# A change to a kernel

A Trainium2 kernel in raw Bass. Each change is traced through the code before it is run; then its result is given, and at the end why.

## The inputs

From the reference program:

~~~python
D_MODEL = 1024
BATCH = 1
SEQ = 512
DEPTH = 2
N_A_LAYERS = DEPTH // 2
N_B_LAYERS = DEPTH - N_A_LAYERS
N_HEADS = 8
A_HEAD_DIM = 64
A_QK_WIDTH = N_HEADS * 2 * A_HEAD_DIM
A_V_WIDTH = N_HEADS * 2 * A_HEAD_DIM
B_GROUPS = ((128, 1), (512, 4), (2048, 16))
B_NUM_GROUPS = len(B_GROUPS)
B_HEAD_DIM = 64
B_QK_WIDTH = B_NUM_GROUPS * N_HEADS * B_HEAD_DIM
B_OUT_WIDTH = N_HEADS * B_HEAD_DIM
Q_BLOCK = 128
REL_BUCKETS = 32
REL_MAX_EXACT = 16
REL_MAX_DIST = 2048
MOE_GROUPS = 4
MOE_EXPERTS_PER_GROUP = 8
MOE_EXPERTS = MOE_GROUPS * MOE_EXPERTS_PER_GROUP
MOE_TOP_K = 2
MOE_HIDDEN = 512
MOE_BLOCK = 128
EPS = 1e-6
kernel_name = 'hybrid_yoco_diffattn_dilated_hmoe'
_drawn_inputs = setup_inputs
def setup_inputs(seed: int = 0) -> dict:
    key = jax.random.key(seed)
    ks = jax.random.split(key, 28)
    D = D_MODEL
    def nrm(k, shape, scale):
        return jax.random.normal(k, shape, jnp.float32) * scale
    def gain(k, shape):
        return 1.0 + 0.02 * jax.random.normal(k, shape, jnp.float32)
    return {
        'x': nrm(ks[0], (BATCH, SEQ, D), 1.0),
        'c': nrm(ks[1], (BATCH, D), 1.0),
        'rel_bias': nrm(ks[2], (REL_BUCKETS, N_HEADS), 0.5),
        'ada_w': nrm(ks[3], (DEPTH, D, 6 * D), 0.02),
        'ada_b': nrm(ks[4], (DEPTH, 6 * D), 0.02),
        'norm_attn': gain(ks[5], (DEPTH, D)),
        'norm_ffn': gain(ks[6], (DEPTH, D)),
        'a_w_qkv': nrm(ks[7], (N_A_LAYERS, D, 2 * A_QK_WIDTH + A_V_WIDTH), D ** -0.5),
        'a_q_norm': gain(ks[8], (N_A_LAYERS, A_HEAD_DIM)),
        'a_k_norm': gain(ks[9], (N_A_LAYERS, A_HEAD_DIM)),
        'a_lambda': nrm(ks[10], (N_A_LAYERS, 4, A_HEAD_DIM), 0.1),
        'a_subln': gain(ks[11], (N_A_LAYERS, 2 * A_HEAD_DIM)),
        'a_w_o': nrm(ks[12], (N_A_LAYERS, A_V_WIDTH, D), A_V_WIDTH ** -0.5),
        'kv_norm': gain(ks[13], (D,)),
        'kv_ada_w': nrm(ks[14], (D, 2 * D), 0.02),
        'kv_ada_b': nrm(ks[15], (2 * D,), 0.02),
        'kv_w': nrm(ks[16], (D, 2 * B_QK_WIDTH), D ** -0.5),
        'kv_k_norm': gain(ks[17], (B_NUM_GROUPS, B_HEAD_DIM)),
        'b_w_q': nrm(ks[18], (N_B_LAYERS, D, B_QK_WIDTH), D ** -0.5),
        'b_q_norm': gain(ks[19], (N_B_LAYERS, B_NUM_GROUPS, B_HEAD_DIM)),
        'b_w_o': nrm(ks[20], (N_B_LAYERS, B_OUT_WIDTH, D), B_OUT_WIDTH ** -0.5),
        'moe_w_group': nrm(ks[21], (DEPTH, D, MOE_GROUPS), D ** -0.5),
        'moe_b_group': nrm(ks[22], (DEPTH, MOE_GROUPS), 0.01),
        'moe_w_expert': nrm(ks[23], (DEPTH, D, MOE_EXPERTS), D ** -0.5),
        'moe_b_expert': nrm(ks[24], (DEPTH, MOE_EXPERTS), 0.01),
        'moe_w_gate': nrm(ks[25], (DEPTH, MOE_EXPERTS, D, MOE_HIDDEN), D ** -0.5),
        'moe_w_up': nrm(ks[26], (DEPTH, MOE_EXPERTS, D, MOE_HIDDEN), D ** -0.5),
        'moe_w_down': nrm(ks[27], (DEPTH, MOE_EXPERTS, MOE_HIDDEN, D), MOE_HIDDEN ** -0.5),
    }
def setup_inputs(seed=0):
    import zlib
    import numpy as np
    out = dict(_drawn_inputs(seed))
    spreads = {}
    factors = {'norm_attn': 7.802,
     'a_q_norm': 8.0,
     'a_k_norm': 6.35,
     'a_subln': 3.907,
     'kv_norm': 8.0,
     'kv_ada_b': 6.49,
     'kv_k_norm': 8.0,
     'b_q_norm': 8.0,
     'moe_b_group': 3.868,
     'moe_b_expert': 5.536}
    for name, (base, spread) in spreads.items():
        noise = np.random.default_rng([zlib.crc32(name.encode()), seed]).standard_normal(out[name].shape)
        drawn = base * np.exp(spread * noise) if base else spread * noise
        out[name] = jnp.asarray(drawn.astype(out[name].dtype))
    for name, factor in factors.items():
        out[name] = (out[name] * factor).astype(out[name].dtype)
    return out
~~~

## The kernel

This version passes the check below. Parts that the changes do not touch are left out, as marked.

~~~python
import math
from contextlib import ExitStack
import numpy as np
import concourse.bass as bass
from concourse import mybir
F32 = mybir.dt.float32
I32 = mybir.dt.int32
ALU = mybir.AluOpType
ACT = mybir.ActivationFunctionType
AX = mybir.AxisListType
ds = bass.ds
P = 128
D = 1024
S = 512
LAYERS = 2
KC = D // P
TC = S // P
H = 8
DH = 64
GROUPS = 3
BUCKETS, MAX_EXACT, MAX_DIST = 32, 16, 2048
NG, PER_G, E, HID = 4, 8, 32, 512
NR = NG + E
EPS = 1e-6
LAM_INIT = 0.8 - 0.6 * math.exp(-0.3 * 0)
NEG = -1e30
RING = 6
HALF = 512
UNUSED = 4096
FDIST = S + P
FALL = FDIST + 2 * P
C_ID, C_TRI, C_ONE = 0, 128, 256
C_IE, C_IG, C_AID, C_IOTA = 384, 416, 420, 428
C_KEY, C_THR, C_NUM, C_MEAN, C_EPS, C_32 = 556, 588, 610, 642, 770, 771
C_END = 772
M_BAND, M_SAME, M_FLIP, M_END = 0, 128, 256, 384
V_C, V_NA, V_NF, V_KN, V_KAB = 0, 8, 24, 40, 48
V_QG, V_KG, V_SUB, V_BQ, V_BK = 64, 65, 66, 67, 70
V_END = 73
N_MOD = 12 + 4 + 12
MOE_BLOCKS = 3 * E
FIXED = 2
WIDE = 10
NB = WIDE + (E - WIDE) // 2
COLS = [0, 1] + [c for i in range(FIXED, WIDE) for c in (i, WIDE + i - FIXED)] + list(range(2 * WIDE - FIXED, NB))
HP = P // 2
OV_ROUNDS = 4
def halves(p):
    return 1 if COLS[p] < WIDE else 2
def rank_of(p, half):
    return COLS[p] if COLS[p] < WIDE else WIDE + 2 * (COLS[p] - WIDE) + half
def moe_order():
    def gate_up(p):
        return [(p, kind, half) for kind in "gu" for half in range(halves(p))]
    order = gate_up(0)
    for p in range(NB):
        if p + 1 < NB:
            order += gate_up(p + 1)
        order += [(p, "d", half) for half in range(halves(p))]
    return order
MOE_ORDER = moe_order()
MOE_AT = {b: n for n, b in enumerate(MOE_ORDER)}
UNITS0, STEPS0 = 24, 20
SEGMENTS = [[(0, 3)], [(0, 2), (0, 0)], [(0, 1), (1, 1)], [(1, 2), (1, 0)], [(1, 3)]]
STEP_AT = {6 * p + at: 5 * p + i for p in range(4) for i, at in enumerate((3, 4, 6, 7, 8))}
N_MOD0 = 20
N_HALF = 2 * (N_MOD - N_MOD0)
ON_POOL = [5, 8, 10, 12, 14, 16]
ON_DVE = [i for i in range(4, N_MOD0) if i not in ON_POOL]
SUM_AT = dict(zip((0, 1, 2, 5, 8, 11, 14, 17, 20, 23), ON_DVE))
REDUCE_AT = {at + 1: [i] for at, i in SUM_AT.items()}
for at, i in zip((4, 7, 8, 10, 13, 16), ON_POOL):
    REDUCE_AT[at] = REDUCE_AT.get(at, []) + [i]
REDUCED = [i for at in sorted(REDUCE_AT) for i in REDUCE_AT[at]]
HALVES_AT = [[i for i in range(N_HALF) if i * 3 // 4 == u] for u in range(12)]
def segments(x):
    out, at = [], 0
    for half, c in SEGMENTS[x % 5]:
        out.append((2 * (x // 5) + half, c, at, (c + 1) * P))
        at += (c + 1) * P
    return out
# ... lines 82 to 98 left out
ORDER, SLOT = block_order()
AT = {b: n for n, b in enumerate(ORDER)}
DMAS = [{"kq": 2, "half": 0}.get(kind, 1) for kind, _, _ in ORDER]
ARRIVED = [16 * sum(DMAS[i] for i in range(n + 1) if SLOT[i] == SLOT[n]) for n in range(len(ORDER))]
PREVIOUS = [max([i for i in range(n) if SLOT[i] == SLOT[n]], default=None) for n in range(len(ORDER))]
def bucket_table():
    dist = np.concatenate([(S - 1) - np.arange(FDIST), 4 * (P - 1 - np.arange(2 * P))])
    n = np.maximum(dist, 0)
    nf = np.maximum(n, 1).astype(np.float32)
    large = MAX_EXACT + (np.log(nf / MAX_EXACT) / math.log(MAX_DIST / MAX_EXACT)
                         * (BUCKETS - MAX_EXACT)).astype(np.int32)
    bucket = np.where(n < MAX_EXACT, n, np.minimum(large, BUCKETS - 1))
    out = np.zeros((BUCKETS + 1, FALL), np.float32)
    out[bucket, np.arange(FALL)] = (dist >= 0)
    out[BUCKETS] = (dist < 0)
    return out
def constants():
# ... lines 116 to 127 left out
    c[:, C_MEAN:C_MEAN + P] = (p // DH == np.arange(P)[None, :] // DH) / DH
    c[:, C_EPS] = EPS
    c[:, C_32] = 1 / 32
    m = np.zeros((P, M_END), np.float32)
# ... lines 132 to 137 left out
    def __init__(self, eng, sem):
        self.eng, self.sem, self.base, self.n, self.it, self.per = eng, sem, 0, 0, 0, 0
    def __call__(self, ins):
        ins.then_inc(self.sem, 1)
        self.n += 1
        self.eng.wait_ge(self.sem, self.it * self.per + (self.base + self.n))
    def enter(self, it, per):
        self.base, self.n, self.it, self.per = self.base + self.n, 0, it, per
    def leave(self, times):
        assert self.n == self.per, (self.n, self.per)
        self.base, self.n, self.it, self.per = self.base + self.per * times, 0, 0, 0
class Signal:
    def __init__(self, sem, base):
        self.sem, self.base = sem, base
    def __call__(self, value):
        return self.sem, value + self.base
def program(nc, t, const, masks, buckets, out):
    with ExitStack() as ctx:
        def sb(name, shape, dt=F32):
            return ctx.enter_context(nc.sbuf_tensor(name, shape, dt))
        def sem(name):
            return ctx.enter_context(nc.semaphore(name))
        def dram(name, shape, dt=F32):
            return nc.dram_tensor(name, shape, dt, kind="Internal").ap()
        ring = sb("ring", [P, RING, KC * HALF])
        X = sb("X", [P, TC * D])
        XN = sb("XN", [P, TC * D])
        HT = sb("HT", [P, KC * S])
        T = sb("T", [P, H * S])
        V = sb("V", [P, TC * GROUPS * HALF])
        W = sb("W", [P, 3840])
        C = sb("C", [P, C_END])
# ... lines 170 to 187 left out
        psum = ctx.enter_context(nc.psum_tensor("psum", [P, 8 * 512], F32))
        bank = [psum[:, 512 * i:512 * (i + 1)] for i in range(8)]
# ... lines 190 to 209 left out
        fb_out, hank_in = sem("fb_out"), sem("hank_in")
        dve_s, act_s, pool_s = sem("dve_step"), sem("act_step"), sem("pool_step")
        out_done = sem("out_done")
        counts = dict(
            ss_ready=TC, rms_arg=TC, rms_root=TC, xn_ready=TC, xt_pe=KC, ht_ready=KC,
            proj_pe=UNITS0, proj_free=UNITS0, sq_ready=16, ms_pe=16, q_root=16, qk_pe=0, qk_t=0,
            s_pe=STEPS0, added=STEPS0, logits=STEPS0, exps=STEPS0, probs=STEPS0, pt_pe=STEPS0, pt=STEPS0,
            o_pe=STEPS0, o_out=STEPS0, sub_arg=4, sub_root=4, sub_ready=4, ot_pe=H, ot_ready=H,
# ... lines 218 to 228 left out
        HTQ, HTP = (ring[:, i, :].rearrange("p (k s) -> p k s", k=KC) for i in (3, 4))
        work = ring[:, 4:6, :].rearrange("p a n -> p (a n)")
        N_TILES, N_STEPS = 24, 16
        SQ = [W[:, 2048 + S * i:2048 + S * (i + 1)] for i in range(2)]
        RS = W[:, 3072:3072 + S]
        PT = [[W[:, 1024 * i + S * hd:1024 * i + S * (hd + 1)] for hd in range(2)] for i in range(2)]
        PB = [work[:, 6144 + 1024 * i:6144 + 1024 * (i + 1)].rearrange("p (h c n) -> p h c n", h=2, c=2) for i in range(2)]
        NM, SM = (W[:, 3584 + 64 * i:3648 + 64 * i].rearrange("p (q h) -> p q h", h=H) for i in range(2))
        OU = XN[:, :].rearrange("p (k t n) -> p k t n", k=2, t=4)
# ... lines 238 to 240 left out
        ACC = [W[:, 2560 + HALF * i:2560 + HALF * (i + 1)] for i in range(2)]
# ... lines 242 to 246 left out
        HALF_ACC = [W[:, 2048 + 256 * i:2304 + 256 * i] for i in range(2)]
        def tile0(p, head, kind):
            at = 512 * ((4 * p + 2 * head + kind) % 8)
            return X[:, at:at + 512]
        stat_pe, w_arg, w_exp, share, share_pe, o_t = (sem("stat_pe"), sem("w_arg"), sem("w_exp"), sem("share"),
                                                       sem("share_pe"), sem("o_t"))
        def kq_tile(n):
            at = 512 * (n % 12)
            return work[:, at:at + 512]
        def by_residue(a):
            return a.rearrange("p (r n) -> p n r", r=4)
        def in_order(a):
            return a.rearrange("p (n r) -> p r n", r=4)
        def residues(a):
            return a.rearrange("p (r n) -> p r n", r=4)
# ... lines 262 to 269 left out
        def slot(n):
            return ring[:, SLOT[n], :]
        half_in = [sem(f"half_in{i}") for i in range(2)]
        def half_slot(i):
            return ring[:, 5, 2048 * (i % 2):2048 * (i % 2 + 1)].rearrange("p (k n) -> p k n", k=KC)
        def slot3(n, k=KC):
            return slot(n).rearrange("p (k m) -> p k m", k=k)
        def arrived(eng, n):
            eng.wait_ge(w_in[SLOT[n]], ARRIVED[n])
        def expert_weights(l, e):
            g = t["moe_w_gate"][l, ds(e, 1)].rearrange("o (k p) n -> p (o k) n", p=P)
            u = t["moe_w_up"][l, ds(e, 1)].rearrange("o (k p) n -> p (o k) n", p=P)
            d = t["moe_w_down"][l, ds(e, 1)].rearrange("o (k p) n -> p (o k) n", p=P)
            return g, u, d
# ... lines 284 to 312 left out
            def slot_free(n):
                if PREVIOUS[n] is not None:
                    used(PREVIOUS[n])
            def load(n, src, k=KC):
                slot_free(n)
                sp.dma_start(slot3(n, k), src).then_inc(w_in[SLOT[n]], 16)
            def columns(w, b):
                return w[:, b * HALF:(b + 1) * HALF].rearrange("(k p) n -> p k n", p=P)
# ... lines 321 to 403 left out
                def gate_diag(to, cols):
                    pool.tensor_tensor(to.rearrange("p (k n) -> p k n", k=KC), ident.unsqueeze(1).broadcast_to([P, KC, P]),
                                       cols.unsqueeze(2).broadcast_to([P, KC, P]), ALU.mult).then_inc(s["diag"].sem, 1)
# ... lines 407 to 443 left out
                def gather(rows, b, signal):
                    pool.indirect_dma_start(V[:, b * D:(b + 1) * D], None, xn_d[l],
                                            bass.IndirectOffsetOnAxis(ap=rows, axis=0),
                                            bounds_check=last_token, oob_is_err=False).then_inc(signal, 16)
                def scatter(rows, b, signal):
                    pool.indirect_dma_start(ys_d[l], bass.IndirectOffsetOnAxis(ap=rows, axis=0),
                                            HT[:, b * D:(b + 1) * D], None,
                                            bounds_check=last_row, oob_is_err=False).then_inc(signal, 16)
                def column(p):
                    return slice(COLS[p], COLS[p] + 1)
# ... lines 454 to 468 left out
                    main_step, step = step, Steps(pool, o["step"].sem)
# ... lines 470 to 492 left out
        def _(act):
# ... lines 494 to 515 left out
            act.wait_ge(setup_dve, 3)
            act.activation(lamw[:, 2:4], lamw[:, 0:2], ACT.Exp).then_inc(setup_act, 1)
            for l in range(LAYERS):
                s, o = sm[l], ov[l]
                mod, scl = mods[l], scls[:, l]
                def root(arg, done, c):
                    act.wait_ge(*arg(c + 1))
                    act.activation(small[:, 8 + c:9 + c], small[:, 4 + c:5 + c], ACT.Sqrt).then_inc(done.sem, 1)
                for c in range(TC):
                    if l == 0 and c == 0:
# ... lines 526 to 535 left out
                if l == 0:
# ... lines 537 to 542 left out
                    for k in range(KC):
                        act.wait_ge(*s["xt_pe"](k + 1))
                        act.activation(ht3[:, k, :], bank[2 + k % 4], ACT.Identity,
                                       bias=mod[:, k:k + 1], scale=scl[:, 0, k:k + 1]).then_inc(s["ht_ready"].sem, 1)
                    def tile_square(n):
                        x = 4 * (n // 6) + (0, 1, None, None, 2, 3)[n % 6]
                        act.wait_ge(*s["proj_pe"](n + 1))
                        if x:
                            act.wait_ge(*s["ms_pe"](x))
                        act.activation(SQ0, bank[n % 2], ACT.Square).then_inc(s["sq_ready"].sem, 1)
                    def tile_root(n):
                        x = 4 * (n // 6) + (0, 1, None, None, 2, 3)[n % 6]
                        act.wait_ge(*s["ms_pe"](x + 1))
                        if n:
                            act.wait_ge(*s["proj_free"](n))
                        act.activation(RS0, bank[2], ACT.Sqrt, bias=C[:, C_EPS:C_EPS + 1]).then_inc(s["q_root"].sem, 1)
                    def step_exps(x):
                        act.wait_ge(*s["logits"](x + 1))
                        for j, (h, c, at, n) in enumerate(segments(x)):
                            for i in range(2):
                                total = S0[:, c, h:h + 1] if i == 0 else small2[:, j:j + 1]
                                ins = act.activation(P0[:, i, at:at + n], P0[:, i, at:at + n], ACT.Exp,
                                                     bias=small[:, 16 + 2 * j + i:17 + 2 * j + i], accum_out=total)
                        ins.then_inc(s["exps"].sem, 1)
                    def step_probs(x):
                        act.wait_ge(*s["pt_pe"](x + 1))
                        act.wait_ge(*s["o_pe"](x))
                        act.activation(PT0, bank[5], ACT.Identity).then_inc(s["pt"].sem, 1)
                    def step_out(x):
                        act.wait_ge(*s["o_pe"](x + 1))
                        for j, (h, c, at, n) in enumerate(segments(x)):
                            act.activation(xn3[:, c, h * P:(h + 1) * P], bank[7][:, j * P:(j + 1) * P], ACT.Identity)
                            ins = act.activation(JUNK0, bank[7][:, j * P:(j + 1) * P], ACT.Square, accum_out=SSQ[:, c, h:h + 1])
                            if j == 0 and len(segments(x)) > 1:
                                step(ins)
                        ins.then_inc(s["o_out"].sem, 1)
                    def sub_root(p):
                        act.wait_ge(*s["sub_arg"](p + 1))
                        act.activation(small[:, 32:40], small[:, 24:32], ACT.Sqrt).then_inc(s["sub_root"].sem, 1)
                    def head_out(h):
                        act.wait_ge(*s["ot_pe"](h + 1))
                        act.activation(OT0[h], bank[(2, 2, 2, 2, 2, 2, 5, 7)[h]], ACT.Identity,
                                       scale=colV[:, V_SUB:V_SUB + 1]).then_inc(s["ot_ready"].sem, 1)
                    step = Steps(act, act_s)
                    for n in range(UNITS0 + 6):
                        if 1 <= n <= UNITS0 and (n - 1) % 6 not in (2, 3):
                            tile_root(n - 1)
                        if n < UNITS0 and n % 6 not in (2, 3):
                            tile_square(n)
                        if n == 1:
                            for h in range(H):
                                act.wait_ge(setup_pe, 4 + h)
                                act.activation(T3[:, h, :], bank[(5, 7)[h % 2]], ACT.Identity).then_inc(setup_act, 1)
                        if n >= 12 and n % 6 < 2:
                            head_out(2 * (n // 6 - 2) + n % 6)
                        if n - 2 in STEP_AT:
                            step_out(STEP_AT[n - 2])
                        if n - 1 in STEP_AT:
                            step_probs(STEP_AT[n - 1])
                        if n in STEP_AT:
                            step_exps(STEP_AT[n])
                        if n >= 11 and n % 6 == 5:
                            sub_root(n // 6 - 1)
                        if n == 28:
                            act.wait_ge(*s["gate_pe"](1))
                            for i in range(2):
                                act.activation(ga_row[0][:, HALF * i:HALF * (i + 1)], bank[3 + i], ACT.Identity).then_inc(
                                    s["gate_row"].sem, 1)
                    for h in (6, 7):
                        head_out(h)
                else:
                    for k in range(KC):
                        act.wait_ge(*s["xt_pe"](k + 1))
                        act.activation(ht3[:, k, :], bank[4 + k % 4], ACT.Identity, bias=kvm[:, k:k + 1],
                                       scale=scl[:, 2, k:k + 1]).then_inc(s["ht_ready"].sem, 1)
                    for k in range(KC):
                        act.wait_ge(*s["ht_ready"](k + 1))
                        act.activation(by_residue(HTP[:, k, :]), ht3[:, k, :].rearrange("p (n r) -> p n r", r=4),
                                       ACT.Identity).then_inc(htp, 1)
                    def tile_square(n):
                        act.wait_ge(*s["qk_pe"](n + 1))
                        if n >= 2:
                            act.wait_ge(*s["ms_pe"](n - 1))
                        act.activation(SQ[n % 2], bank[n % 2], ACT.Square).then_inc(s["sq_ready"].sem, 1)
                    def tile_root(n):
                        act.wait_ge(*s["ms_pe"](n + 1))
                        if n:
                            act.wait_ge(*s["qk_t"](n))
                        act.activation(RS, bank[2], ACT.Sqrt, bias=C[:, C_EPS:C_EPS + 1]).then_inc(s["q_root"].sem, 1)
                    def step_exps(x):
                        hp, i = divmod(x, 4)
                        act.wait_ge(*s["logits"](x + 1))
                        for hd in range(2):
                            for cc in range(2):
                                lo = P if i == 0 and cc == 0 else 0
                                q = 4 * (i // 2) + 2 * (i % 2) + cc
                                a = PB[x % 2][:, hd, cc, lo:]
                                ins = act.activation(a, a, ACT.Exp, bias=NM[:, q, 2 * hp + hd:2 * hp + hd + 1],
                                                     accum_out=SM[:, q, 2 * hp + hd:2 * hp + hd + 1])
                        ins.then_inc(s["exps"].sem, 1)
                    def step_probs(x):
                        lo = P if x % 4 == 0 else 0
                        act.wait_ge(*s["pt_pe"](x + 1))
                        if x >= 2:
                            act.wait_ge(*s["o_pe"](x - 1))
                        act.activation(PT[x % 2][0][:, lo:], bank[5][:, lo:], ACT.Identity).then_inc(turned[0].sem, 1)
                    def step_out(x):
                        hp, i = divmod(x, 4)
                        act.wait_ge(*s["o_pe"](x + 1))
                        to = OU[:, i // 2, hp, :]
                        act.activation(to if i == 1 else in_order(to), bank[7] if i == 1 else residues(bank[7]),
                                       ACT.Identity).then_inc(s["o_out"].sem, 1)
                    for n in range(N_TILES + 6):
                        if 1 <= n <= N_TILES:
                            tile_root(n - 1)
                        if n < N_TILES:
                            tile_square(n)
                        x = 4 * (n // 6 - 1)
                        if n >= 6:
                            at = n % 6
                            if at in (3, 5):
                                step_out(x + at - 2)
                            if 1 <= at <= 4:
                                step_probs(x + at - 1)
                            if at <= 3:
                                step_exps(x + at)
                    act.wait_ge(w_arg, 1)
                    act.activation(HT[0:H, 2048:3072], HT[0:H, 2048:3072], ACT.Exp).then_inc(w_exp, 1)
                if l == 1:
                    act.wait_ge(*s["gate_pe"](1))
                    for i in range(2):
                        act.activation(ga_row[1][:, HALF * i:HALF * (i + 1)], bank[6 + i], ACT.Identity).then_inc(
                            s["gate_row"].sem, 1)
                for c in range(TC):
                    act.wait_ge(*s["y_added"](TC + c + 1))
                    if c:
                        act.wait_ge(*s["ss2"](c))
                    act.activation(W[:, 1024:1024 + D], x3[:, c, :], ACT.Square,
                                   accum_out=small[:, c:c + 1]).then_inc(s["ss2"].sem, 1)
                    if c:
                        root(s["arg2"], s["root2"], c - 1)
                root(s["arg2"], s["root2"], TC - 1)
                for k in range(KC):
# ... lines 686 to 688 left out
                    act.activation(ht3[:, k, :], bank[4 + k % 4][:, :], ACT.Identity,
                                   bias=mod[:, 24 + k:25 + k], scale=scl[:, 1, k:k + 1]).then_inc(s["ht2"].sem, 1)
                act.wait_ge(*s["route_e"](1))
                act.activation(small2[:, 20:36], small2[:, 20:36], ACT.Exp).then_inc(s["route_e_done"].sem, 1)
                act.wait_ge(*s["route_e"](2))
                act.activation(small2[:, 36:40], small2[:, 36:40], ACT.Exp).then_inc(s["route_e_done"].sem, 1)
                act.wait_ge(*s["gate_pe"](2))
                for i in range(2):
# ... lines 697 to 702 left out
                def rows_t(e, b):
                    for r in range(2):
                        act.wait_ge(*s["xr_pe"](e * 2 + (r + 1)))
                        if r == 0 and e >= 2:
                            act.wait_ge(*s["gu_pe"](e * 2 - 2))
                        for q in range(4):
                            k = 4 * r + q
                            ins = act.activation(V[:, 2 * D + b * D + k * P:2 * D + b * D + (k + 1) * P],
                                                 bank[0][:, q * P:(q + 1) * P], ACT.Identity,
                                                 bias=mod[:, 24 + k:25 + k], scale=scl[:, 1, k:k + 1])
                        ins.then_inc(s["xr_t"].sem, 1)
                def silu(e, b):
                    act.wait_ge(*s["gu_pe"](e * 2 + 1))
                    if e >= 2:
                        act.wait_ge(*s["hid_pe"](e - 1))
                    act.activation(V[:, 4 * D + b * HALF:4 * D + (b + 1) * HALF], bank[2 + b][:, :],
                                   ACT.Silu).then_inc(s["silu"].sem, 1)
                def y_half(e, b):
                    act.wait_ge(*s["dn_pe"](e * 2 + 1))
                    if e >= 2:
                        act.wait_ge(*s["scat"][b](16 * (e // 2)))
                    act.activation(HT[:, b * D:b * D + HALF], bank[6][:, :], ACT.Identity).then_inc(s["y_evac"].sem, 1)
# ... lines 725 to 735 left out
                with act.If(most > 0):
                    for bb in range(OV_ROUNDS):
                        with act.Fori(0, E) as e:
                            u0 = bb * E
                            for r in range(2):
                                act.wait_ge(*o["xr_pe"](e * 2 + (2 * u0 + r + 1)))
                                for q in range(4):
                                    k = 4 * r + q
                                    ins = act.activation(V[:, 2 * D + k * P:2 * D + (k + 1) * P],
                                                         bank[0][:, q * P:(q + 1) * P], ACT.Identity,
                                                         bias=mod[:, 24 + k:25 + k], scale=scl[:, 1, k:k + 1])
                                ins.then_inc(o["xr_t"].sem, 1)
                            act.wait_ge(*o["gu_pe"](e * 2 + (2 * u0 + 1)))
# ... lines 749 to 752 left out
        def _(dve):
# ... lines 754 to 778 left out
            for l in range(LAYERS):
                s, o = sm[l], ov[l]
                mod, scl = mods[l], scls[:, l]
                def mean_square(sq, arg, c):
                    dve.wait_ge(*sq(c + 1))
                    dve.tensor_scalar(small[:, 4 + c:5 + c], small[:, c:c + 1], 1.0 / D, EPS, ALU.mult, ALU.add).then_inc(arg.sem, 1)
                def normalised(root, ready, c):
                    dve.wait_ge(*root(c + 1))
                    step(dve.reciprocal(small[:, 12 + c:13 + c], small[:, 8 + c:9 + c]))
                    dve.tensor_scalar(xn3[:, c, :], x3[:, c, :], small[:, 12 + c:13 + c], None, ALU.mult).then_inc(ready.sem, 1)
                def norm(sq, arg, root, ready):
                    for c in range(TC):
                        mean_square(sq, arg, c)
                        if c:
                            normalised(root, ready, c - 1)
                    normalised(root, ready, TC - 1)
                def scales(scl, which, at, gain):
                    return dve.scalar_tensor_tensor(scl[:, which, :], at, 1.0, colV[:, gain:gain + KC],
                                                    ALU.add, ALU.mult)
                def mod_sum_of(acc, w, signal):
                    step(dve.tensor_scalar(acc, w[:, 0, :], cact[:, 0:1], None, ALU.mult))
                    for k in range(1, KC):
                        ins = dve.scalar_tensor_tensor(acc, w[:, k, :], cact[:, k:k + 1], acc, ALU.mult, ALU.add)
                        if k < KC - 1:
                            step(ins)
                    ins.then_inc(signal, 1)
                def half_columns(i):
                    at = 4 * N_MOD0 + 2 * i
                    dve.wait_ge(mod_red, N_MOD0 + i + 1)
                    dve.tensor_tensor(modall[:, at:at + 2], bank[6][:, at:at + 2], colA[:, at - 16:at - 14], ALU.add).then_inc(mod_col, 1)
                def mod_columns(i):
                    dve.wait_ge(mod_red, i + 1 if i < 4 else 4 + REDUCED.index(i) + 1)
                    bias = (colA[:, 4 * i:4 * i + 4] if i < 12 else
                            colV[:, V_KAB + 4 * (i - 12):V_KAB + 4 * (i - 11)] if i < 16 else
                            colA[:, 48 + 4 * (i - 16):48 + 4 * (i - 15)])
                    dve.tensor_tensor(modall[:, 4 * i:4 * i + 4], bank[6][:, 4 * i:4 * i + 4], bias, ALU.add).then_inc(mod_col, 1)
                if l == 0:
                    norm(s["ss_ready"], s["rms_arg"], s["rms_root"], s["xn_ready"])
# ... lines 817 to 820 left out
                    def unit_out(n):
# ... lines 822 to 828 left out
                        else:
                            head, kind = j // 4, j % 2
                            dve.wait_ge(*s["q_root"](4 * p + 2 * head + kind + 1))
                            step(dve.reciprocal(RS0, RS0))
                            if p >= 2:
                                dve.wait_ge(*s["s_pe"](5 * (p - 1) - (2 if head == 0 else 0)))
# ... lines 835 to 837 left out
                    def step_mix(x):
                        segs = segments(x)
                        dve.wait_ge(*s["exps"](x + 1))
                        step(dve.reciprocal(small2[:, 4:4 + len(segs)], small2[:, 0:len(segs)]))
                        for j, (h, c, at, n) in enumerate(segs):
                            ins = dve.tensor_scalar(small2[:, 8 + j:9 + j], small2[:, 4 + j:5 + j], S0[:, c, h:h + 1], nlam[:, 0:1],
                                                    ALU.mult, ALU.mult)
                        step(ins)
                        for j, (h, c, at, n) in enumerate(segs):
                            ins = dve.scalar_tensor_tensor(P0[:, 0, at:at + n], P0[:, 1, at:at + n], small2[:, 8 + j:9 + j],
                                                           P0[:, 0, at:at + n], ALU.mult, ALU.add)
                        ins.then_inc(s["probs"].sem, 1)
# ... lines 850 to 865 left out
                    def sub_mean(p):
                        heads = slice(2 * p, 2 * p + 2)
                        t0, t1 = (a.rearrange("p (c h) -> p c h", c=TC) for a in (small2[:, 16:24], small[:, 24:32]))
                        dve.wait_ge(*s["o_out"](5 * p + 5))
                        step(dve.scalar_tensor_tensor(t0, S0[:, :, heads], EPS, S0[:, :, heads], ALU.mult, ALU.mult))
                        dve.scalar_tensor_tensor(t1, SSQ[:, :, heads], 1.0 / P, t0, ALU.mult, ALU.add).then_inc(s["sub_arg"].sem, 1)
                    def sub_norm(p):
                        dve.wait_ge(*s["sub_root"](p + 1))
                        step(dve.reciprocal(small2[:, 24:32], small[:, 32:40]))
                        v4 = xn3[:, :, 2 * P * p:2 * P * (p + 1)].rearrange("p c (h n) -> p c h n", h=2)
                        f = small2[:, 24:32].rearrange("p (c h) -> p c h", c=TC)
                        dve.tensor_tensor(v4, v4, f.unsqueeze(3).broadcast_to([P, TC, 2, P]), ALU.mult).then_inc(
                            s["sub_ready"].sem, 1)
                    for n in range(UNITS0 + 6):
                        if 1 <= n <= UNITS0:
                            unit_out(n - 1)
                        if n - 1 in STEP_AT:
                            step_mix(STEP_AT[n - 1])
                        if n >= 11 and n % 6 == 5:
                            sub_mean(n // 6 - 1)
                        for i in REDUCE_AT.get(n - 1, []):
                            mod_columns(i)
                        if n in SUM_AT:
                            i = SUM_AT[n]
                            m = ON_DVE.index(i)
                            arrived(dve, AT["mod", 0, i])
                            dve.wait_ge(mod_red, 4 if m == 0 else 4 + REDUCED.index(ON_DVE[m - 1]) + 1)
                            mod_sum_of(ACC[0], slot3(AT["mod", 0, i]), mod_sum)
                        if n in STEP_AT:
                            step_top(STEP_AT[n])
                        if n >= 11 and n % 6 == 5:
                            sub_norm(n // 6 - 1)
                        if n == 25:
                            dve.wait_ge(mod_col, N_MOD0)
                            scales(scl, 1, mod[:, 32:40], V_NF)
                            for which, at, gain in ((2, kvm[:, 8:16], V_KN), (0, mods[1][:, 8:16], V_NA + KC)):
                                ins = scales(scls[:, 1], which, at, gain)
                            ins.then_inc(mod_ready, 1)
                else:
                    for k in range(KC):
                        dve.wait_ge(*s["ht_ready"](k + 1))
                        dve.tensor_scalar(HTQ[:, k, :], bank[4 + k % 4], scl[:, 0, k:k + 1], mod[:, k:k + 1], ALU.mult, ALU.add).then_inc(q_ht, 1)
                    for u in range(GROUPS * TC):
                        g, c = divmod(u, TC)
                        dve.wait_ge(*s["proj_pe"](u + 1))
                        dve.tensor_copy(val[1][:, c, g * HALF:(g + 1) * HALF], bank[u % 4]).then_inc(s["proj_free"].sem, 1)
                        for i in HALVES_AT[u]:
                            dve.wait_ge(half_in[i % 2], 16 * (i // 2 + 1))
                            if i >= 2:
                                dve.wait_ge(mod_red, N_MOD0 + i - 1)
                            mod_sum_of(HALF_ACC[i % 2], half_slot(i), mod_sum)
                        if u:
                            for i in HALVES_AT[u - 1]:
                                half_columns(i)
                    for i in HALVES_AT[11]:
                        half_columns(i)
                    dve.wait_ge(mod_col, N_MOD0 + N_HALF)
                    scales(scl, 1, mod[:, 32:40], V_NF + KC).then_inc(mod_ready, 1)
                    def tile_norm(n):
                        g, kind = (n % 6) // 2, n % 2
                        gain = (V_BQ if kind else V_BK) + g
                        dve.wait_ge(*s["q_root"](n + 1))
                        step(dve.reciprocal(RS, RS))
                        if n >= 12:
                            dve.wait_ge(*s["s_pe"](4 * (n // 6 - 1)))
                        to, a, b = kq_tile(n), bank[n % 2], RS
                        if g:
                            to, a, b = by_residue(to), a.rearrange("p (n r) -> p n r", r=4), b.rearrange("p (n r) -> p n r", r=4)
                        dve.scalar_tensor_tensor(to, a, colV[:, gain:gain + 1], b, ALU.mult, ALU.mult).then_inc(s["qk_t"].sem, 1)
                    def step_probs(x):
                        lo = P if x % 4 == 0 else 0
                        dve.wait_ge(*s["pt_pe"](x + 1))
                        if x >= 2:
                            dve.wait_ge(*s["o_pe"](x - 1))
                        dve.tensor_copy(PT[x % 2][1][:, lo:], bank[6][:, lo:]).then_inc(turned[1].sem, 1)
                    def step_top(x):
                        hp, i = divmod(x, 4)
                        q = 4 * (i // 2) + 2 * (i % 2)
                        table = T3[:, 2 * hp:2 * hp + 2, 256:512] if i < 2 else T3[:, 2 * hp:2 * hp + 2, 0:256]
                        scores = psum[:, 3 * S:5 * S].rearrange("p (h c n) -> p h c n", h=2, c=2)
                        dve.wait_ge(*s["s_pe"](x + 1))
                        if x >= 2:
                            dve.wait_ge(*s["pt_pe"](x - 1))
                        if i == 0:
                            dve.tensor_tensor(PB[x % 2][:, :, 0, P:], scores[:, :, 0, P:], table[:, :, P:], ALU.add)
                            dve.tensor_tensor(PB[x % 2][:, :, 1, :], scores[:, :, 1, :], table, ALU.add).then_inc(s["added"].sem, 1)
                        else:
                            dve.tensor_tensor(PB[x % 2], scores, table.unsqueeze(2).broadcast_to([P, 2, 2, 256]),
                                              ALU.add).then_inc(s["added"].sem, 1)
                        dve.wait_ge(*s["added"](x + 1))
                        heads = slice(2 * hp, 2 * hp + 2)
                        if i == 0:
                            dve.tensor_reduce(NM[:, q, heads], PB[x % 2][:, :, 0, P:], AX.X, ALU.max, negate=True)
                            dve.tensor_reduce(NM[:, q + 1, heads], PB[x % 2][:, :, 1, :], AX.X, ALU.max,
                                              negate=True).then_inc(s["logits"].sem, 1)
                        else:
                            dve.tensor_reduce(NM[:, q:q + 2, heads].rearrange("p c h -> p h c"), PB[x % 2], AX.X, ALU.max,
                                              negate=True).then_inc(s["logits"].sem, 1)
                    for n in range(N_TILES + 6):
                        if 1 <= n <= N_TILES:
                            tile_norm(n - 1)
                        x = 4 * (n // 6 - 1)
                        if n >= 6:
                            at = n % 6
                            if 1 <= at <= 4:
                                step_probs(x + at - 1)
                            if at <= 3:
                                step_top(x + at)
                    picks = W[0:H, 2560:3072]
                    step(dve.tensor_copy(picks.rearrange("p (h n) -> p h n", h=H),
                                         ident[0:H, 0:H].unsqueeze(2).broadcast_to([H, H, DH])))
                    e0, e1, za, zb = (HT[0:H, 2048 + S * i:2048 + S * (i + 1)].rearrange("p (n r) -> p n r", r=4)
                                      for i in range(4))
                    nm0, sm0 = (bank[i][0:H].rearrange("p (n r) -> p n r", r=4) for i in (0, 2))
                    nm1, sm1 = (by_residue(bank[i][0:H]) for i in (1, 3))
                    dve.wait_ge(stat_pe, 1)
# ... lines 982 to 988 left out
                    step(dve.tensor_tensor(za, za, zb, ALU.add))
                    step(dve.reciprocal(za, za))
                    dve.tensor_tensor(e0, e0, za, ALU.mult)
                    dve.tensor_tensor(e1, e1, za, ALU.mult).then_inc(share, 1)
# ... lines 993 to 1012 left out
                A = 2 * TC
                LG = W[:, 0:TC * NR].rearrange("p (c n) -> p c n", c=TC)
                gl, el = LG[:, :, 0:NG], LG[:, :, NG:NR]
                EQ = W[:, 144:272].rearrange("p (c n) -> p c n", c=TC)
                EQG = W[:, 144:160].rearrange("p (c n) -> p c n", c=TC)
                OH = [W[:, 3072 + 128 * i:3200 + 128 * i].rearrange("p (c n) -> p c n", c=TC) for i in range(2)]
                OHS = W[:, 3072:3328].rearrange("p (a n) -> p a n", n=E)
                EM = W[:, 528:656].rearrange("p (c n) -> p c n", c=TC)
# ... lines 1021 to 1026 left out
                PR = W[:, 0:A * E].rearrange("p (a n) -> p a n", n=E)
                GE = W[:, 256:256 + A * (NB + 1)].rearrange("p (a n) -> p a n", n=NB + 1)
                OB = W[:, 432:432 + A * NB].rearrange("p (a n) -> p a n", n=NB)
                BIG = W[:, 1024:1024 + E * E].rearrange("p (i n) -> p i n", n=E)
# ... lines 1031 to 1037 left out
                def over(a, n):
                    return a.unsqueeze(2).broadcast_to([P, TC, n])
                def per_chunk(a, n):
                    return a.unsqueeze(1).broadcast_to([P, TC, n])
# ... lines 1042 to 1065 left out
                step(dve.tensor_reduce(gsum, eg, AX.X, ALU.add))
                step(dve.reciprocal(gw, gsum))
                dve.wait_ge(*s["route_e_done"](2))
                step(dve.tensor_scalar(den, e21, 1.0, None, ALU.add))
                step(dve.reciprocal(p1, den))
                step(dve.tensor_tensor(gates[:, 0, :], p1, gw, ALU.mult))
                step(dve.tensor_tensor(gates[:, 1, :], gates[:, 0, :], e21, ALU.mult))
                def across(a, n):
                    return a.unsqueeze(1).broadcast_to([P, n, E])
                def along(a, n):
                    return a.unsqueeze(2).broadcast_to([P, E, n])
# ... lines 1077 to 1105 left out
                def slot_table(value, n, to_dst, to_tok, signal, at):
                    dve.tensor_scalar(to_dst, value, float(UNUSED), None, ALU.add)
                    step(dve.tensor_scalar(W[:, at:at + n], value, float(UNUSED), None, ALU.add))
                    step(dve.tensor_scalar(W[:, at + E:at + E + n], W[:, at:at + n], float(S), float(-S), ALU.is_ge, ALU.mult))
                    dve.tensor_tensor(to_tok, W[:, at:at + n], W[:, at + E:at + E + n], ALU.add).then_inc(signal, 1)
# ... lines 1111 to 1122 left out
                    def every_head(a):
                        return a.unsqueeze(1).broadcast_to([P, H, P])
# ... lines 1125 to 1127 left out
                def hidden(e, b):
                    dve.wait_ge(*s["silu"](e + 1))
                    dve.wait_ge(*s["gu_pe"](e * 2 + 2))
                    at = V[:, 4 * D + b * HALF:4 * D + (b + 1) * HALF]
                    dve.tensor_tensor(at, at, bank[4 + b][:, :], ALU.mult).then_inc(s["hid"].sem, 1)
                def hidden_t(e, b):
                    dve.wait_ge(*s["hid_pe"](e + 1))
                    if e >= 2:
                        dve.wait_ge(*s["dn_pe"](e * 2 - 2))
                    dve.tensor_copy(V[:, 5 * D + b * HALF:5 * D + (b + 1) * HALF], bank[1][:, :]).then_inc(s["hid_t"].sem, 1)
                def y_half(e, b):
                    dve.wait_ge(*s["dn_pe"](e * 2 + 2))
                    dve.wait_ge(*s["y_evac"](e * 2 + 1))
                    if e >= 2:
                        dve.wait_ge(*s["scat"][b](16 * (e // 2)))
                    dve.tensor_copy(HT[:, b * D + HALF:(b + 1) * D], bank[7][:, :]).then_inc(s["y_evac"].sem, 1)
# ... lines 1144 to 1203 left out
        def _(pe):
# ... lines 1205 to 1239 left out
            for l in range(LAYERS):
                s, o = sm[l], ov[l]
                if l == 0:
# ... lines 1243 to 1281 left out
                    def tile_ms(n):
                        x = 4 * (n // 6) + (0, 1, None, None, 2, 3)[n % 6]
                        pe.wait_ge(*s["sq_ready"](x + 1))
                        pe.wait_ge(*s["q_root"](x))
                        if n >= 12:
                            pe.wait_ge(*s["ot_ready"](min(2 * (n // 6 - 2) + n % 6 + 1, 2 * (n // 6 - 1))))
                        pe.matmul(bank[2], C[:, C_MEAN:C_MEAN + P], SQ0, start=True, stop=True).then_inc(s["ms_pe"].sem, 1)
                    def head_turn(h):
                        b = bank[(2, 2, 2, 2, 2, 2, 5, 7)[h]]
                        pe.wait_ge(*s["sub_ready"](h // 2 + 1))
                        if h < 6:
                            pe.wait_ge(*s["q_root"](min(4 * (h // 2 + 2) + h % 2, 16)))
                            if h:
                                pe.wait_ge(*s["ot_ready"](h))
                        for c in range(TC):
                            ins = pe.transpose(b[:, c * P:(c + 1) * P], xn3[:, c, h * P:(h + 1) * P], ident)
                        ins.then_inc(s["ot_pe"].sem, 1)
                    def step_scores(x):
                        p = x // 5
                        pe.wait_ge(*s["proj_free"](6 * p + (2 if x % 5 < 2 else 6)))
                        pe.wait_ge(*s["added"](x))
                        for h, c, at, n in segments(x):
                            k, q = tile0(p, h % 2, 0), tile0(p, h % 2, 1)
                            for i in range(2):
                                r = slice(i * DH, (i + 1) * DH)
                                ins = pe.matmul(bank[3 + i][:, at:at + n], q[r, c * P:(c + 1) * P], k[r, 0:n],
                                                start=True, stop=True)
                        ins.then_inc(s["s_pe"].sem, 1)
                    def step_turn(x):
                        pe.wait_ge(*s["probs"](x + 1))
                        pe.wait_ge(*s["pt"](x))
                        for h, c, at, n in segments(x):
                            for i in range(c + 1):
                                ins = pe.transpose(bank[5][:, at + i * P:at + (i + 1) * P], P0[:, 0, at + i * P:at + (i + 1) * P], ident)
                        ins.then_inc(s["pt_pe"].sem, 1)
                    def step_values(x):
                        p = x // 5
                        pe.wait_ge(*s["proj_free"](6 * p + 4))
                        pe.wait_ge(*s["pt"](x + 1))
                        pe.wait_ge(*s["o_out"](x))
                        for j, (h, c, at, n) in enumerate(segments(x)):
                            for i in range(c + 1):
                                ins = pe.matmul(bank[7][:, j * P:(j + 1) * P], PT0[:, at + i * P:at + (i + 1) * P],
                                                val[0][:, i, h * P:(h + 1) * P], start=(i == 0), stop=(i == c))
                        ins.then_inc(s["o_pe"].sem, 1)
                    def out_part(u, ks):
                        hf, c = divmod(u, TC)
                        w3 = slot3(AT["wo", 0, hf])
                        for k in ks:
                            ins = pe.matmul(bank[WO_BANK[u]], OT0[k][:, c * P:(c + 1) * P], w3[:, k, :],
                                            start=(k == 0), stop=(k == KC - 1))
                        if ks[-1] == KC - 1:
                            ins.then_inc(s["wo_pe"].sem, 1)
# ... lines 1335 to 1393 left out
                else:
# ... lines 1395 to 1402 left out
                    def half_reduce(u):
                        if u == 0:
                            pe.wait_ge(q_ht, KC)
                        for i in HALVES_AT[u]:
                            at = 4 * N_MOD0 + 2 * i
                            pe.wait_ge(mod_sum, len(ON_DVE) + i + 1)
                            pe.wait_ge(mod_col, N_MOD0 + i)
                            for j in range(2):
                                ins = pe.matmul(bank[6][:, at + j:at + j + 1], HALF_ACC[i % 2][:, j * P:(j + 1) * P],
                                                ones[:, 0:1], start=True, stop=True)
                            ins.then_inc(mod_red, 1)
# ... lines 1414 to 1431 left out
                    def tile_ms(n):
                        pe.wait_ge(*s["sq_ready"](n + 1))
                        if n:
                            pe.wait_ge(*s["q_root"](n))
                        else:
                            pe.wait_ge(*s["proj_free"](11))
                        pe.matmul(bank[2], C[:, C_MEAN:C_MEAN + P], SQ[n % 2], start=True, stop=True).then_inc(s["ms_pe"].sem, 1)
# ... lines 1439 to 1477 left out
                    def step_turn(x):
                        pe.wait_ge(*s["exps"](x + 1))
                        for hd in range(2):
                            pe.wait_ge(*turned[hd](x))
                            for j in range(1 if x % 4 == 0 else 0, 4):
                                ins = pe.transpose(bank[5 + hd][:, j * P:(j + 1) * P],
                                                   PB[x % 2][:, hd, j // 2, (j % 2) * P:(j % 2 + 1) * P], ident)
                        ins.then_inc(s["pt_pe"].sem, 1)
# ... lines 1486 to 1599 left out
                def rows(p, r):
                    b = p % 2
                    if r == 0:
                        pe.wait_ge(*s["gath"][b](16 * (p // 2 + 1)))
                    if p or r:
                        pe.wait_ge(*s["xr_t"](p * 2 + r))
                    for q in range(4):
                        k = 4 * r + q
                        ins = pe.transpose(bank[0][:, q * P:(q + 1) * P], V[:, b * D + k * P:b * D + (k + 1) * P], ident)
                    ins.then_inc(s["xr_pe"].sem, 1)
# ... lines 1610 to 1627 left out
                def hidden_t(p):
                    b = p % 2
                    pe.wait_ge(*s["hid"](p + 1))
                    if p:
                        pe.wait_ge(*s["hid_t"](p))
                    for k in range(4):
                        at = 4 * D + b * HALF + k * P
                        ins = pe.transpose(bank[1][:, k * P:(k + 1) * P], V[:, at:at + P], ident)
                    ins.then_inc(s["hid_pe"].sem, 1)
# ... lines 1637 to 1710 left out
N_VEC = 6 + 4 + 4 + 3
WO_BANK = (0, 1, 6, 2, 3, 4, 0, 1)
_INS = ['x', 'c', 'rel_bias', 'ada_w', 'ada_b', 'norm_attn', 'norm_ffn', 'a_w_qkv', 'a_q_norm', 'a_k_norm',
# ... lines 1714 to 1716 left out
def kernel(**inputs):
# ... lines 1718 to 1721 left out
    def declare(name, a):
        arrays[f"in_{name}_dram"] = a
        return nc.dram_tensor(f"in_{name}_dram", a.shape, mybir.dt.from_np(a.dtype), kind="ExternalInput").ap()
# ... lines 1725 to 1728 left out
    out = nc.dram_tensor("out_0_dram", (1, S, D), F32, kind="ExternalOutput").ap()
# ... lines 1730 to 1733 left out
~~~

## The check

Each version is built for the chip and then run in the instruction-level simulator with its race detector on. The run must end, and the outputs must be finite and agree with the reference within bounds. A version can fail by a data race, a semaphore race, a deadlock, NaN or inf, wrong values, a read of memory that it has not written, or a refusal by the build. The simulator fills memory that was never written with NaN and refuses most reads of bytes that still belong to an earlier tile.

## Change 1, to the kernel above

~~~diff
--- before.py
+++ after.py
@@ -611,6 +611,7 @@
                     for h in (6, 7):
                         head_out(h)
                 else:
+                    act.add_instruction(mybir.InstLoadActFuncSet(name=nc.get_next_instruction_name(), act_func_set_id=6))
                     for k in range(KC):
                         act.wait_ge(*s["xt_pe"](k + 1))
                         act.activation(ht3[:, k, :], bank[4 + k % 4], ACT.Identity, bias=kvm[:, k:k + 1],
@@ -628,7 +629,9 @@
                         act.wait_ge(*s["ms_pe"](n + 1))
                         if n:
                             act.wait_ge(*s["qk_t"](n))
-                        act.activation(RS, bank[2], ACT.Sqrt, bias=C[:, C_EPS:C_EPS + 1]).then_inc(s["q_root"].sem, 1)
+                        act.activation(RS, bank[2], ACT.Ln, bias=C[:, C_EPS:C_EPS + 1]).then_inc(act_s, 1)
+                        act.wait_ge(act_s, n+1+ 8)
+                        act.activation(RS, RS, ACT.Exp, scale=-0.5).then_inc(s["q_root"].sem, 1)
                     def step_exps(x):
                         hp, i = divmod(x, 4)
                         act.wait_ge(*s["logits"](x + 1))
@@ -925,7 +928,6 @@
                         g, kind = (n % 6) // 2, n % 2
                         gain = (V_BQ if kind else V_BK) + g
                         dve.wait_ge(*s["q_root"](n + 1))
-                        step(dve.reciprocal(RS, RS))
                         if n >= 12:
                             dve.wait_ge(*s["s_pe"](4 * (n // 6 - 1)))
                         to, a, b = kq_tile(n), bank[n % 2], RS
~~~

### Trace

1. The diff, hunk by hunk.
 - Hunk 1: in the `l == 1` branch of the scalar queue, adds `InstLoadActFuncSet` with `act_func_set_id=6`, with no semaphore, before the `ht_ready` loop.
 - Hunk 2: in layer 1's `tile_root(n)`, the single `Sqrt` from `bank[2]` to `RS` becomes `Ln` from `bank[2]` to `RS` incrementing `act_s`, a wait `act_s >= n+1+8`, then `Exp` with `scale=-0.5` in place on `RS`, incrementing `q_root`.
 - Hunk 3: in layer 1's vector `tile_norm(n)`, drops `step(dve.reciprocal(RS, RS))`, one `dve_s` increment and its wait.

2. Values. Before: RS = 1/sqrt(ms + eps). After: exp(-0.5 * ln(ms + eps)), the same quantity. The Trainium skill (ScalarE: Activation LUTs) gives out = func(scale * in + bias), so the bias enters before Ln and the scale before Exp. `bank[2]` holds a mean of squares through `C_MEAN`, so it is nonnegative, and eps keeps the Ln argument positive. The Exp error of up to 165 ULP is about 2e-5 relative, small.

3. Is the constant 8 the real count on `act_s`? In layer 0, `step = Steps(act, act_s)` is created and `step(ins)` is printed in `step_out`, under `j == 0 and len(segments(x)) > 1`. `SEGMENTS` per five steps: lengths 1, 2, 2, 2, 1. Three have two segments, and `STEPS0 = 20` gives four repeats, hence 12 increments if all twenty steps run. `STEP_AT` has 4 * 5 = 20 entries, at n = 3, 4, 6, 7, 8 up to 21, 22, 24, 25, 26; `step_out` runs at n - 2, up to n = 28, inside the range of 30. So 12 increments, not 8.

4. Does `step` count j == 0 once per two-segment step? `SEGMENTS[1]`, `[2]`, `[3]` each have two tuples; yes, once each. So before layer 1 `act_s` stands at 12 at least, plus any increments in omitted lines of the scalar queue.

5. What does the wait then see? For n = 0 the Ln makes the count 13, while the wait asks for 0+1+8 = 9. The semaphore is already 12, so the wait passes before the Ln completes. For n = 1: asks 10, already 13 before its Ln. For n = 23: asks 32, with 35 before its Ln and 36 after. The threshold is always at least four behind, so it never waits for the adjacent Ln. Could the 12 be fewer by a reset? `Steps` only adds, and the printed code has no clear. Could omitted lines lower it? Increments only raise it, and a higher base leaves the wait more stale.

6. Does the queue order close the Ln to Exp dependency? Ln writes `RS`, Exp reads and writes `RS`. The skill page on VectorE notes that a same-engine read-after-write needs a semaphore, and the kernel's own `Steps` waits after each such increment. The nearest producer guarantee would be `act_s >= 13` for n = 0; 9 does not give it. No other semaphore stands between the two instructions. Thus read-after-write on `RS` is unordered on every trip.

7. Would the stale wait be anything worse, such as a hang? It can only pass early, so no deadlock arises. Later users of `act_s`: the `Steps` object carries its own `n` of 12; if it is used again after layer 1 with a rebased count, its waits would be met early by 24 extra increments. Printed layer 1 lines show no `step(` on the scalar engine, so this stays secondary.

8. Hunk 3's removal: `dve.wait_ge(*s["q_root"](n + 1))` still orders the read of `RS` after Exp. `Ln(n)` waits `qk_t >= n`, signalled by the vector instruction that read `RS`, so write-after-read closes. The removed `step` lowers both increment and expected count, since `Steps` counts itself. `bank[2]`: `tile_ms(n)` waits `q_root(n)`, which fires on Exp(n-1); the Exp does not read `bank[2]`, and with the stale wait Exp completion is what speaks for Ln, behind it in an in-order queue.

9. Hunk 1: the load takes no operands. Whether set 6 contains Ln, Exp, Identity and Square is not stated; the skill says a set with both ln and exp exists, and that the compiler back end places loads itself. A refusal or a wrong table is possible but unsupported by the lines.

10. Weighing: the wait constant disagrees with the 12 increments on every trip, so Ln's write and Exp's read of `RS` are unordered from n = 0 on. The build has no visible reason to refuse and nothing hangs. The forecast is a data race on `RS`, with the activation set id as the lesser doubt.

Verdict before the run: it fails with a data race (chance of passing: 8 in 100).

### Result

The version failed with a data race.

~~~text
RaceCondition: Single-core race (core 0)
READ(W) without proper synchronization with prior op WRITE(W) which is Activation instruction #502, but this READ is only synchronized with Activation instructions through #501.
Prior Instruction I-3383 : ACT Activation wait:S[ms_pe]>=17 out=[dt.float32@W_set+3072:[[3840, 128], [1, 512]]] in=[dt.float32@psum_set+1024:[[4096, 128], [1, 512]], dt.float32@C_set+770:[[772, 128], [1, 1]], 1, 0] func=ActivationFunctionType.Ln  update:S[act_step]++1
Current Instruction I-3385 : ACT Activation wait:S[act_step]>=9 out=[dt.float32@W_set+3072:[[3840, 128], [1, 512]]] in=[dt.float32@W_set+3072:[[3840, 128], [1, 512]], 0, -0.5, 0] func=ActivationFunctionType.Exp  update:S[q_root]++1
~~~

## Trying a fix

Steps 3 to 6 found this fault. The message shows it at n = 0: the `Ln`, instruction #502, writes `RS` (`W` from 3072), and the `Exp` waits only for `act_step` at 9, a count that the 12 increments of layer 0 already pass. The repair must wait for the `Ln` itself.

~~~diff
--- before.py
+++ after.py
@@ -630,6 +630,5 @@
                         if n:
                             act.wait_ge(*s["qk_t"](n))
-                        act.activation(RS, bank[2], ACT.Ln, bias=C[:, C_EPS:C_EPS + 1]).then_inc(act_s, 1)
-                        act.wait_ge(act_s, n+1+ 8)
+                        step(act.activation(RS, bank[2], ACT.Ln, bias=C[:, C_EPS:C_EPS + 1]))
                         act.activation(RS, RS, ACT.Exp, scale=-0.5).then_inc(s["q_root"].sem, 1)
                     def step_exps(x):
~~~

The `Steps` object of layer 0 is still bound to `step` and keeps its count, so the wait becomes 13 at n = 0 and 36 at n = 23, each reached only when that trip's `Ln` completes. `q_root` then also vouches for the read of `bank[2]`. The remaining risks are a left-out line that rebinds `step` or raises `act_s` outside it, the set id 6, and the dropped vector wait. The printed waits on `qk_t` and `q_root` cover the uses of `RS`. Chance of passing: 85 in 100.

The patched version passed the check.

The run bears out the forecast: with the wait taken from `Steps`, the simulator finds no race, and nothing else fails. The patch cures the fault and gives up no part of the change. It orders the `Ln` before its own `Exp`. That `step` keeps its binding past left-out lines was assumed, and the pass is consistent with it. The patched version was not run on a chip, and no run tested the table load or the dropped reciprocal alone.

## Why change 1 failed

The rule that decides the case is that a read of what the same engine wrote just before, with no explicit drain between, needs a wait that cannot be met before that write completes. It comes from the message and from the VectorE page of the Trainium skill. Before the change one `Sqrt` wrote `RS` and nothing on the scalar engine read it back. The reciprocal, on the vector engine, stood behind `q_root`.

That page's ScalarE evidence is an accumulator output used as a scale, so whether this in-place read of 512 columns goes stale on a chip is unclear (not run).

The trace in hindsight. The forecast was right, and steps 3 to 6 decided it. The gap is the same from first trip to last: 9 against 13 at n = 0, 10 against 14 at n = 1, 32 against 36 at n = 23.

Step 4 left room for increments in omitted lines; more would only widen the gap. Step 9's doubt about set 6 is settled for the check only, since the patched version keeps that load and passes. Step 8's ordering of `RS` and `bank[2]` raised no report there either.

To carry over. When an added instruction borrows a semaphore that a counting helper already uses, recount every earlier increment before trusting a literal wait value. Compare the wait with the count after the adjacent producer, on the first trip and the last.
